# A change to a kernel

A Trainium2 kernel in Tile. Each change is traced through the code before it is run; then its result is given, and at the end why.

## The inputs

From the reference program:

~~~python
D_MODEL = 1024
BATCH = 1
SEQ = 256
DEPTH = 2
GRID_W = 64
CTX_LEN = 256
N_MIXERS = 2
N_HEADS = 16
HEAD_DIM = D_MODEL // N_HEADS
NA_KH = 8
NA_KW = 16
NA_QCB = NA_KW
NA_KCB = 2 * NA_KW
WA_KV_HEADS = 4
WA_GROUPS = N_HEADS // WA_KV_HEADS
WA_WINDOW = 128
WA_BLOCK = 128
D_FF = 2816
FFN_RES = 0.5
ROPE_BASE = 10000.0
N_MOD = 9
ALPHA = (2 * DEPTH) ** 0.25
BETA = (8 * DEPTH) ** -0.25
LN_EPS = 1e-5
NEG_INF = -1e30
N_NA_LAYERS = (DEPTH + 1) // 2
N_WA_LAYERS = DEPTH // 2
SGU_HEADS = 4
SGU_HEAD_DIM = 64
SGU_W = SGU_HEADS * SGU_HEAD_DIM
CHUNK = 128
FNET_GROUPS = 4
FNET_GROUP_DIM = 64
FNET_W = FNET_GROUPS * FNET_GROUP_DIM
MLA_HEADS = 4
QK_NOPE_DIM = 128
QK_ROPE_DIM = 64
QK_DIM = QK_NOPE_DIM + QK_ROPE_DIM
V_DIM = 128
Q_LORA = 256
KV_LORA = 128
MLA_W = MLA_HEADS * V_DIM
Q_BLOCK = 128
ROPE_THETA = 10000.0
OFF_U = 0
OFF_V = OFF_U + SGU_W
OFF_F = OFF_V + SGU_W
OFF_Q = OFF_F + FNET_W
OFF_KV = OFF_Q + Q_LORA
OFF_KR = OFF_KV + KV_LORA
N_EXPERTS = 16
EPS = 1e-6
def setup_inputs(seed=0):
    out = dict(first_inputs(seed))
    for name, value in second_inputs(seed + 1).items():
        if name != "x":
            out[name + "_2"] = value
    return out
def setup_inputs(seed=0):
    import zlib
    import numpy as np
    out = dict(_drawn_inputs(seed))
    spreads = {}
    factors = {'ctx': 3.528,
     'b_mod': 7.356,
     'na_rpb': 8.0,
     'wa_sinks': 8.0,
     'ctx_2': 3.392,
     'b_ada_2': 4.233,
     'sgu_norm_2': 8.0,
     'b_sgu_2': 8.0,
     'q_lora_norm_2': 8.0,
     'kv_lora_norm_2': 8.0,
     'q_norm_2': 8.0,
     'k_norm_2': 8.0}
    for name, (base, spread) in spreads.items():
        noise = np.random.default_rng([zlib.crc32(name.encode()), seed]).standard_normal(out[name].shape)
        drawn = base * np.exp(spread * noise) if base else spread * noise
        out[name] = __import__('jax').numpy.asarray(drawn.astype(out[name].dtype))
    for name, factor in factors.items():
        out[name] = (out[name] * factor).astype(out[name].dtype)
    return out
~~~

## The kernel

This version passes the check below. Parts that the changes do not touch are left out, as marked.

~~~python
from contextlib import ExitStack
import numpy as np
import concourse.bacc as bacc
import concourse.bass as bass
import concourse.tile as tile
from concourse import mybir
from concourse.bass_utils import run_bass_kernel_spmd
F32 = mybir.dt.float32
F32R = mybir.dt.float32r
AF = mybir.ActivationFunctionType
ALU = mybir.AluOpType
AX = mybir.AxisListType.X
P = 128
D = 1024
KT = D // P
NT = 512
HALF = 256
FT = 22
FH = FT // 2
ALPHA = 4.0 ** 0.25
LN_EPS = 1e-5
RMS_EPS = 1e-6
NEG = -1e30
LOWEST = -3e38
QK_SCALE = 192.0 ** -0.5
BLK1 = [(0, l, c) for l in range(2) for c in range(9)]
BLK2 = [(1, l, c) for l in range(2) for c in range(6)]
CHUNKS = BLK1 + BLK2
CI = {c: i for i, c in enumerate(CHUNKS)}
PE_CHUNKS = [(0, 0, 0), (0, 0, 1)]
DV_CHUNKS = [c for c in CHUNKS if c not in PE_CHUNKS]
EARLY = 3
RING = 6, 7, 0, 1, 2, 3, 4, 5
FILLS = [(56, 72), (64, 32)]
def chunk_variants(ch):
    b, l, c = ch
    if l == 1 and ((b == 0 and c > 4) or (b == 1 and c > 1)):
        return (0,)
    return (0, 1)
def is_gate(ch):
    b, l, c = ch
    return c % 3 == 2
def constants():
# ... lines 44 to 52 left out
    out["ropeT"] = np.stack(
        [np.tile(cos64.T, (2, 1)), np.tile(sin64.T, (2, 1))], 1
# ... lines 55 to 80 left out
    out["iota"] = np.tile(np.arange(32, dtype=f), (P, 1))
# ... lines 82 to 89 left out
    def kmajor(w):
        k = w.shape[-2] // P
        w = w.reshape(*w.shape[:-2], k, P, w.shape[-1])
        return np.swapaxes(w, -3, -2)
    def halves(w):
        w = kmajor(w)
        w = w.reshape(*w.shape[:-1], 2, 512)
        return c(np.moveaxis(w, -2, -4))
# ... lines 98 to 177 left out
def build(nc, tc, a, out, es, probe=None, stop=None):
    V, S, G, T = nc.vector, nc.scalar, nc.gpsimd, nc.tensor
    uid = [0]
    def nm(s):
        uid[0] += 1
        return f"{s}_{uid[0]}"
    def pool(name, stack=es, space=None, side="left"):
        kw = {"space": space} if space else {"reuse_waits": "tile", "side": side}
        return stack.enter_context(tc.tile_pool(name=name, bufs=1, **kw))
    cst = pool("cst")
    per = pool("per")
    dn, fb = [None], [None]
    ps = pool("ps", space=bass.MemoryType.PSUM)
# ... lines 191 to 193 left out
    def set_banks(**kw):
        roles.clear()
        roles.update(kw)
    def bank(role):
        ids = roles[role]
        i = turn[role] = (turn.get(role, -1) + 1) % len(ids)
        return ps.tile([P, 512], F32, tag=f"p{ids[i]}", name=nm("p" + role))
    FFN_BANKS = dict(B=(0, 1, 2, 3), A=(4, 5, 6, 7), U0=(4, 5), U1=(6, 7), U2=(0, 1), G=(4, 5), U=(6, 7))
    ATT_BANKS = dict(
        L=(0, 1, 2, 3), B=(0, 1), R=(0, 1), T=(2, 3), A=(4, 5, 6, 7), S=(4, 5, 6), O=(7,),
        U0=(4, 5), U1=(6, 7),
    )
    MIX_BANKS = dict(U0=(4, 5, 6, 7), U1=(4, 5, 6, 7), A=(0, 1, 2, 3), B=(4, 5, 6, 7), H=(4, 5), T=(6, 7), S=(0, 1, 2, 3), O=(4, 5), R=(4, 5), L=(6, 7))
    EXP_BANKS = dict(
        A=(4, 5, 6, 7), B=(0, 1, 2, 3), R=(4, 5, 0, 1), X0=(2, 3), X1=(0, 1),
    )
    set_banks(**FFN_BANKS)
    def const(name, where=None):
        t = (where or cst).tile(list(a[name].shape), F32, name=nm(name))
        nc.sync.dma_start(t, a[name])
        return t
    def mm3(o, lh, ll, rh, rl, start, stop):
        T.matmul(o, lh, rh, start=start, stop=False)
        T.matmul(o, lh, rl, start=False, stop=False)
        T.matmul(o, ll, rh, start=False, stop=stop)
    last_dve = [None]
    ident = const("ident")
    x = [per.tile([P, D], F32, tag=f"x{t}", bufs=1, name=f"x{t}") for t in range(4)]
    mc = cst.tile([P, len(CHUNKS), 2, KT], F32, name="mc")
    def row():
        return dn[0].tile([P, D], F32, tag="raw", bufs=6, name=nm("raw"))
    def raw(src, shape):
        t = row()
        n = int(np.prod(shape))
        v = t[:, :n]
        if len(shape) == 2:
            v = v.rearrange("p (a b) -> p a b", b=shape[1])
        nc.sync.dma_start(v, src)
        return v
    def first_operand():
        new_u()
        uh, ul = uh_ul
        sc = cst.tile([P, 2, KT], F32, tag="affs", bufs=2, name=nm("affs"))
        tags = ["modw", "modw", "modw", "lnr0", "lnr1"]
        bufs = {"modw": 3, "lnr0": 1, "lnr1": 1}
        def modulation(j):
            b = bank("G")[:, :HALF]
            for hf in range(2):
                tag = tags[(2 * j + hf) % 5]
                w = fb[0].tile([P, 4, HALF], F32, tag=tag, bufs=bufs[tag], name=nm("wm"))
# ... lines 244 to 254 left out
            sb = dn[0].tile([P, 512], F32, tag="rt", bufs=2, name=nm("pes"))[:, :HALF]
# ... lines 256 to 265 left out
        def operand(j):
# ... lines 267 to 269 left out
            u32 = dn[0].tile([P, 2, HALF], F32, tag="u32", bufs=2, name=nm("u32"))
# ... lines 271 to 289 left out
    class Dense:
        def __init__(self, stack):
            weights, rest = pool(nm("dw"), stack), pool(nm("dn"), stack)
            self.of = dict.fromkeys(["raw"] + [f"w{i}" for i in range(4)], weights)
            self.rest = rest
        def tile(self, shape, dtype, tag, **kw):
            return self.of.get(tag, self.rest).tile(shape, dtype, tag=tag, **kw)
    def dense(stack):
        dn[0] = Dense(stack)
# ... lines 299 to 304 left out
    silc = fb[0].tile([P, KT, 32], F32, name="silc")
    V.memset(silc, 0.0)
    S.activation(silc[:, :, 0:2], ccol[:, :, 0:2], AF.Silu)
    halfneg = cst.tile([P, 8], F32, name="halfneg")
    last_dve[0] = V.memset(halfneg, -0.5)
    lncol = const("lncol", fb[0])
    zeros = fb[0].tile([P, HALF], F32, name="zeros")
    V.memset(zeros, 0.0)
    cb = {}
    def cond_rows(b):
        for v in range(2):
            t = fb[0].tile([P, D], F32, tag=f"cb{v}", name=nm("cb"))
            nc.scalar.dma_start(t, a["crow"][2 * b + v].partition_broadcast(P))
            S.activation(t, t, AF.Silu)
            cb[(b, v)] = t
    def filler():
        done_rows = set()
        for ch in DV_CHUNKS:
# ... lines 323 to 327 left out
            for j in range(KT):
                w = fb[0].tile([P, D], F32, tag="modw", bufs=3, name=nm("modw"))
                nc.sync.dma_start(w, src[:, j])
                with tc.issue_after(last_dve[0].ins):
                    for v in chunk_variants(ch):
                        junk = fb[0].tile([P, D], mybir.dt.bfloat16, tag="junk", name=nm("junk"))
# ... lines 334 to 347 left out
    def fill(n=1):
        for _ in range(n):
            ch = next(fill_it, None)
            if ch is None:
                if fill_at[0] is not None:
                    fill_done.add(fill_at[0])
                return False
            if fill_at[0] not in (None, ch):
                fill_done.add(fill_at[0])
            fill_at[0] = ch
        return True
    class Pace:
        def __init__(self, total, steps):
            self.total, self.steps, self.at, self.n = total, steps, 0, 0
        def __call__(self, w):
            self.at += w
            while self.n < self.total and self.n * self.steps < self.total * self.at:
                self.n += 1
                fill()
    def need(ch):
        if ch in PE_CHUNKS:
            return
        while ch not in fill_done:
            if not fill():
                break
    def mcol(ch, v, k):
        return mc[:, CI[ch], v, k : k + 1]
    def gate_scratch(ch, nv, role="B"):
        need(ch)
        n = nv * KT
        tb = bank(role)
        T.transpose(tb[:n, :P], mc[:, CI[ch], :nv].rearrange("p v k -> p (v k)"), ident)
        sb = per.tile([2 * KT, P], F32, tag="grs", bufs=1, name=nm("grs"))
        V.tensor_copy(sb[:n], tb[:n, :P])
        scr = dr.tile([nv, KT, P], F32, name=nm("gscr"))
        G.dma_start(scr.rearrange("v a b -> (v a) b"), sb[:n])
        return scr
    def gate_rows(ch, nv, scr=None):
        scr = gate_scratch(ch, nv) if scr is None else scr
        gates = {}
        for v in range(nv):
            gates[v] = per.tile([P, D], F32, tag=f"gate{v}", name=nm("gate"))
            row = scr[v : v + 1].rearrange("o a b -> o (a b)")
            G.dma_start(gates[v], row.to_broadcast([P, D]))
        return gates
    def split(src, on=V):
# ... lines 394 to 396 left out
        w = dn[0].tile([P, 2, 1024], F32R, tag=f"w{i}", bufs=1, name=nm("w"))
# ... lines 398 to 407 left out
    def new_u(n=NT):
        uh_ul[0] = dn[0].tile([P, KT, n], F32R, tag="uh", name=nm("uh"))
        uh_ul[1] = dn[0].tile([P, KT, n], F32R, tag="ul", name=nm("ul"))
    def to_u(src, v, sc, sh, uh, ul, role=None, c0=None):
        c0 = v * HALF if c0 is None else c0
        c1 = c0 + HALF
        for kk in range(KT // 2):
# ... lines 415 to 423 left out
            u32 = dn[0].tile([P, 2, HALF], F32, tag="u32", bufs=2, name=nm("u32"))
            for k2 in range(2):
# ... lines 426 to 428 left out
                )
            ks = slice(2 * kk, 2 * kk + 2)
            V.tensor_copy(uh[:, ks, c0:c1], u32)
            V.tensor_tensor(
                ul[:, ks, c0:c1], u32, uh[:, ks, c0:c1].bitcast(F32), ALU.subtract
            )
    def ffn_affine(b, l, c_sh, ln=None):
        sc = cst.tile([P, 2, KT], F32, tag="affs", bufs=2, name=nm("affs"))
        sh = cst.tile([P, 2, KT], F32, tag="affh", bufs=2, name=nm("affh"))
# ... lines 438 to 447 left out
    def project(units, lhs, toks, evac, tag="A", tail=1, each=None, between=None):
        units = list(units)
        banks = {}
        toks = list(toks)
        if tail == 4 and len(toks) == 2:
            tail = 2
        step = len(toks) // 2 if tail > 1 else 2
        pairs = [toks[i : i + step] for i in range(0, len(toks), step)]
        n_head = max(0, len(units) - tail)
        def run(i, w, ks, ts):
            wh, wl = w
            n = wh.shape[-1]
            for t in ts:
                if i == 0:
                    banks[t] = bank(tag)
                for kk, k in enumerate(ks):
                    lh, ll = lhs(k, t)
                    mm3(
                        banks[t][:, :n],
                        lh,
                        ll,
                        wh[:, kk],
                        wl[:, kk],
                        start=(i == 0 and kk == 0),
                        stop=(i == len(units) - 1 and kk == len(ks) - 1),
                    )
                if i == len(units) - 1:
                    evac(t, banks[t][:, :n])
        for i in range(n_head):
            w, ks = units[i]()
            run(i, w, ks, toks)
            if each:
                each()
        last = [units[i]() for i in range(n_head, len(units))]
        for j, ts in enumerate(pairs):
            if between:
                between(j)
            for i, (w, ks) in enumerate(last):
                run(n_head + i, w, ks, ts)
    def wunits(src, nk, per_split):
        n = int(src.shape[-1])
        def unit(s0, s1):
            return lambda: (split(raw(src[:, s0:s1], (s1 - s0, n))), range(s0, s1))
        return [unit(s0, min(nk, s0 + per_split)) for s0 in range(0, nk, per_split)]
    def residual(gates, coef, alpha, dh, add=G):
        def evac(t, y):
            sl = slice(dh * 512, dh * 512 + 512)
            tmp = dn[0].tile([P, 512], F32, tag="rt", bufs=2, name=nm("rt"))
            V.scalar_tensor_tensor(tmp, y, coef, gates[t // 2][:, sl], ALU.mult, ALU.mult)
            if alpha is None:
                add.tensor_tensor(x[t][:, sl], x[t][:, sl], tmp, ALU.add)
            else:
                V.scalar_tensor_tensor(
                    x[t][:, sl], x[t][:, sl], alpha, tmp, ALU.mult, ALU.add
                )
        return evac
    def ln_tile(t, st):
        mv = per.tile([P, 2], F32, tag="mv", bufs=4, name=nm("mv"))
        V.bn_aggr(mv, st)
        V.tensor_scalar(mv[:, 1:2], mv[:, 1:2], LN_EPS, None, ALU.add)
        root = G.tensor_tensor(mv[:, 1:2], mv[:, 1:2], halfneg[:, 0:1], ALU.pow)
        V.tensor_scalar(x[t], x[t], mv[:, 0:1], mv[:, 1:2], ALU.subtract, ALU.mult)
        return root
    def stats(t, dh, st):
        V.bn_stats(st[:, dh], x[t][:, dh * 512 : dh * 512 + 512])
    def ln_rows(ln):
        r = []
        for j in range(2):
            t = fb[0].tile([P, D], F32, tag=f"lnr{j}", name=nm("lnr"))
            G.dma_start(t, a["lnrow"][ln, j].partition_broadcast(P))
            r.append(t)
        return r
    def ln_finish(t, rows, eng=G):
        eng.tensor_tensor(x[t], x[t], rows[0], ALU.mult)
        eng.tensor_tensor(x[t], x[t], rows[1], ALU.add)
# ... lines 523 to 526 left out
        def part(v):
            roots = [ln_tile(t, sts[t]) for t in (2 * v, 2 * v + 1)]
            to_u(x, v, sc, sh, uh, ul)
            return roots[-1]
        last = part(0)
        def rest():
            with tc.issue_after((part(1) if len(toks) > 2 else last).ins):
                for t in toks:
                    ln_finish(t, rows)
        return rest
    def ffn(l, j, toks, rest, fills, beside=None):
# ... lines 538 to 542 left out
        with ExitStack() as st:
            gp = pool(nm("gp"), st)
            sts = {t: per.tile([P, 2, 6], F32, tag="st", bufs=8, name=nm("st")) for t in toks}
            c_sh = 0 if j == 0 else 6
            gates = None
            for fh in range(2):
# ... lines 549 to 551 left out
                def part(f, w, o, cols):
                    for k in range(KT):
                        mm3(
                            o[:, cols],
                            w[0][:, k],
                            w[1][:, k],
                            uh[:, k, cols],
                            ul[:, k, cols],
                            start=k == 0,
                            stop=k == KT - 1,
                        )
                def finish(f):
                    pa, pv = accs.pop(f)
                    sa = gp.tile([P, NT], F32, tag="sa", bufs=2, name=nm("sa"))
                    S.activation(sa[:, :n], pa[:, :n], AF.Silu)
                    V.tensor_tensor(sa[:, :n], sa[:, :n], pv[:, :n], ALU.mult)
                    gh = gp.tile([P, NT], F32R, tag="gh", bufs=FH, name=nm("gh"))
                    gl = gp.tile([P, NT], F32R, tag="gl", bufs=FH, name=nm("gl"))
                    S.activation(gh[:, :n], sa[:, :n], AF.Copy)
                    V.tensor_tensor(gl[:, :n], sa[:, :n], gh[:, :n].bitcast(F32), ALU.subtract)
                    gts[f % FH] = (gh, gl)
                def weights(f, on=V):
                    return [
                        split(raw(a["ffin"][fi, f, :, i * D : (i + 1) * D], (KT, P)), on)
                        for i in range(2)
                    ]
# ... lines 578 to 597 left out
                elif fh == 0:
                    lead = []
                    for f in fs[:2]:
                        ws = weights(f)
                        accs[f] = (bank("B"), bank("B"))
                        for i in range(2):
                            part(f, ws[i], accs[f][i], slice(0, HALF))
                        lead.append((f, ws))
                    rest()
                    for f, ws in lead:
                        if nv == 2:
                            for i in range(2):
                                part(f, ws[i], accs[f][i], slice(HALF, NT))
                        finish(f)
                    fs = fs[2:]
# ... lines 613 to 625 left out
                    def evac(t, y):
                        res(t, y)
                        if fh == 1:
                            stats(t, dh, sts[t])
# ... lines 630 to 649 left out
    def __init__(self, d):
        self.__dict__.update(d)
def first_block(env):
    e = Env(env)
    nc, a, V, S, G, T, nm, bank, per = e.nc, e.a, e.V, e.S, e.G, e.T, e.nm, e.bank, e.per
# ... lines 655 to 674 left out
    for j in range(2):
        rows.append(e.row())
        nc.scalar.dma_start(rows[j], a["lnrow"][5, j].partition_broadcast(P))
    for t in range(2):
        mv = e.per.tile([P, 2], F32, tag="mv", bufs=4, name=nm("mv"))
# ... lines 680 to 684 left out
def second_context(e):
    for t in (2, 3):
        e.nc.scalar.dma_start(e.x[t], e.a["ctx2"][(t - 2) * P : (t - 1) * P])
    sc, sh = e.ffn_affine(1, 0, 0)
    e.to_u({t: normed(e, e.row(), t) for t in (2, 3)}, 1, sc, sh, *e.uh_ul, role="U2")
    e.mix_affine[0] = sc, sh
def softmax_rows(e, pool, rows, sinks=None, scale=1.0):
    V, S, nm, per = e.V, e.S, e.nm, e.per
    n = len(rows)
    st = per.tile([P, 5, n], F32, tag="sm", bufs=6, name=nm("sm"))
    outs = []
    for i, (s, bias) in enumerate(rows):
        w = int(s.shape[-1])
        p = pool.tile(
# ... lines 699 to 712 left out
        else:
            V.tensor_reduce(m, s, AX, ALU.max)
        outs.append(p)
    V.tensor_scalar(st[:, 1], st[:, 0], -scale, None, ALU.mult)
    for i, ((s, bias), p) in enumerate(zip(rows, outs)):
        S.activation(p, s if bias is None else p, AF.Exp, bias=st[:, 1, i : i + 1],
                     scale=scale, accum_out=st[:, 3, i : i + 1])
# ... lines 720 to 728 left out
def transpose_probs(e, pt, outs, nkb):
    V, S, T = e.V, e.S, e.T
    for qt, p in enumerate(outs):
        b = e.bank("T").rearrange("p (a b) -> p a b", a=4)
        for kb in range(nkb):
            T.transpose(b[:, kb], p[:, kb * P : kb * P + P], e.ident)
        cp = V.tensor_copy if qt == 0 else S.copy
        cp(pt[:, :, qt * P : qt * P + P], b[:, :nkb])
ROWS = [slice(0, 64), slice(64, 128)]
def head_parts(e, pool, src, tag, scale, keys, bufs=1):
    V, S, nm = e.V, e.S, e.nm
    n = int(src.shape[-1])
    def tile(i):
        return pool.tile([P, n], F32R, tag=f"{tag}{i}", bufs=bufs, name=nm("hp"))
    hi = [tile(j) for j in range(2)]
    lo = tile(2) if keys else None
    for j in range(2):
        r, o = ROWS[j], ROWS[1 - j]
        S.activation(hi[j][r], src[r], AF.Copy, scale=scale)
        h = hi[j][r].bitcast(F32)
        if keys:
            V.tensor_copy(hi[j][o], hi[j][r])
            V.tensor_tensor(lo[r], src[r], h, ALU.subtract)
        else:
            V.scalar_tensor_tensor(hi[j][o], src[r], scale, h, ALU.mult, ALU.subtract)
    return hi, lo
def attend_rows(e, pool, q, k, bias, sinks, with_ctx):
    T = e.T
    kh, kl = k
    def dot(b, j, qc, kc):
        r = ROWS[j]
        T.matmul(b, q[j][:, qc], kh[j][:, kc], start=True, stop=False)
        T.matmul(b, q[j][r, qc], kl[r, kc], start=False, stop=True)
    lat, sk = [], []
    for j in range(2):
        for qt in range(2):
            b = e.bank("S")
            dot(b, j, slice(qt * P, qt * P + P), slice(0, NT))
            lat.append((b, bias(j, qt)))
            sk.append(sinks(j) if sinks else None)
    jobs = [(softmax_rows(e, pool, lat, sk if sinks else None), 0, 4)]
    if with_ctx:
        ctx = []
        for j in range(2):
            b = e.bank("S").rearrange("p (a b) -> p a b", a=2)
            for qt in range(2):
                c0 = HALF + qt * P
                dot(b[:, qt], j, slice(c0, c0 + P), slice(HALF, NT))
                ctx.append((b[:, qt], None))
        jobs.append((softmax_rows(e, pool, ctx), 2, 2))
    return jobs
def attend_values(e, jobs, v, vcol, o):
    T = e.T
    rs = ROWS
    for outs, k0, nkb in jobs:
        pts = []
        for j in range(2):
            pt = e.fb[0].tile([P, 4, HALF], F32, tag="modw", bufs=3, name=e.nm("pt"))
            transpose_probs(e, pt[:, :nkb], outs[2 * j : 2 * j + 2], nkb)
            pts.append(pt)
        c = slice(0, HALF) if k0 == 0 else slice(HALF, NT)
        for kb in range(nkb):
            for j in range(2):
                T.matmul(
                    o[rs[j], c], v[k0 + kb][:, vcol(j)], pts[j][:, kb],
                    start=kb == 0, stop=kb == nkb - 1, tile_position=(0, 64 * j),
                )
def head_outputs(e, pool, n):
    oh, ol = e.uh_ul
    kept = pool.tile([P, KT - 1, n], F32, name=e.nm("kept"))
    def split(k, o):
        e.S.activation(oh[:, k, :n], o, AF.Copy)
        e.V.tensor_tensor(ol[:, k, :n], o, oh[:, k, :n].bitcast(F32), ALU.subtract)
    def take(k, o):
        if k >= KT - 1:
            split(k, o)
            return
        e.V.tensor_copy(kept[:, k], o)
        if k == KT - 2:
            for i in range(KT - 1):
                split(i, kept[:, i])
    return take
def neighborhood(e, rest):
    nc, a, V, S, G, T, nm, per = e.nc, e.a, e.V, e.S, e.G, e.T, e.nm, e.per
    uh, ul = e.uh_ul
    with ExitStack() as st:
        pool = e.pool(nm("na"), st)
        take = head_outputs(e, pool, NT)
        def lhs(k, t):
            return uh[:, k, t * P : t * P + P], ul[:, k, t * P : t * P + P]
        def values(dh):
            v = [pool.tile([P, 512], F32, tag=f"v{t}", name=nm("v")) for t in range(4)]
            e.project(
                e.wunits(a["nav"][dh], KT, 2), lhs, range(4),
                lambda t, y: S.copy(v[t], y),
            )
            return v
        vals, qks, rows = {}, {}, {}
        def qk_weights(hp):
            return [
                e.split(e.raw(a["naqk"][hp, :, i * D : (i + 1) * D], (KT, P)))
                for i in range(2)
            ]
        def products(b, w, c):
            for k in range(KT):
                e.mm3(b[:, c], w[0][:, k], w[1][:, k], uh[:, k, c], ul[:, k, c],
                      k == 0, k == KT - 1)
        def close_qk(hp, bs):
            q = head_parts(e, pool, bs[0], "q", 0.125, False)[0]
            qks[hp] = q, head_parts(e, pool, bs[1], "k", 1.0, True)
        def project_qk(hp):
            ws = qk_weights(hp)
            bs = [e.bank("B") for _ in range(2)]
            for i in range(2):
                products(bs[i], ws[i], slice(0, NT))
            close_qk(hp, bs)
        def score(hp):
            bt = e.fb[0].tile([P, 2, 2, HALF], F32, tag=f"lnr{hp % 2}", name=nm("nab"))
            for rq in range(4):
                nc.scalar.dma_start(
                    bt[64 * (rq % 2) : 64 * (rq % 2) + 64, rq // 2],
                    a["nabias"][:, 2 * hp : 2 * hp + 2, 3 - rq : 7 - rq],
                )
            q, k = qks.pop(hp)
            rows[hp] = attend_rows(e, pool, q, k, lambda j, qt: bt[:, qt, j], None, True)
        def finish(hp):
            o = e.bank("O")
            attend_values(
                e, rows.pop(hp), vals[hp // 4],
                lambda j: slice((2 * (hp % 4) + j) * 64, (2 * (hp % 4) + j) * 64 + 64), o,
            )
            take(hp, o)
        lead = []
        for hp in range(2):
            ws = qk_weights(hp)
            bs = [e.bank("L") for _ in range(2)]
            for i in range(2):
                products(bs[i], ws[i], slice(0, HALF))
            lead.append((ws, bs))
        rest()
        for hp, (ws, bs) in enumerate(lead):
            for i in range(2):
                products(bs[i], ws[i], slice(HALF, NT))
            if hp == 0:
                close_qk(0, bs)
        vals[0] = values(0)
        score(0)
        for hp in range(KT):
            if hp == 0:
                close_qk(1, lead[1][1])
            elif hp + 1 < KT:
                project_qk(hp + 1)
            if hp == 4:
                vals[1] = values(1)
            finish(hp)
            if hp + 1 < KT:
                score(hp + 1)
    return close_attention(e, 0, a["nao"], uh, ul, range(4))
def close_attention(e, l, wo, oh, ol, toks):
    gates = e.gate_rows((0, l, 5), len(toks) // 2)
    sts = {t: e.per.tile([P, 2, 6], F32, tag="st", bufs=8, name=e.nm("st")) for t in toks}
    def lhs(k, t):
        return oh[:, k, t * P : t * P + P], ol[:, k, t * P : t * P + P]
    for dh in range(2):
        res = e.residual(gates, 1.0, ALPHA, dh)
        def evac(t, y):
            res(t, y)
            e.stats(t, dh, sts[t])
        e.project(e.wunits(wo[dh], KT, 2), lhs, toks, evac, tail=4 if dh else 1)
    return sts
def window(e, rest):
    nc, a, V, S, G, T, nm, per = e.nc, e.a, e.V, e.S, e.G, e.T, e.nm, e.per
    uh, ul = e.uh_ul
    with ExitStack() as st:
        pool = e.pool(nm("wa"), st)
        v = [pool.tile([P, HALF], F32, name=nm("v")) for _ in range(4)]
        take = head_outputs(e, pool, HALF)
        rope = pool.tile([P, 2, HALF], F32, name=nm("rope"))
        nc.scalar.dma_start(rope, a["ropeT"])
        rot = pool.tile([P, P], F32, name=nm("rot"))
        nc.scalar.dma_start(rot, a["rot"])
        mask = pool.tile([P, 2, HALF], F32, name=nm("mask"))
        nc.scalar.dma_start(mask, a["wamask"])
        sink = pool.tile([P, 16], F32, name=nm("sink"))
        nc.scalar.dma_start(sink, a["sinks"][0].partition_broadcast(P))
        def lhs(k, t):
            return uh[:, k, t * P : t * P + P], ul[:, k, t * P : t * P + P]
        def evac(t, y):
            S.copy(v[t], y)
        def roped(b, n):
            t = e.dn[0].tile([P, NT], F32, tag="rt", bufs=2, name=nm("roped"))[:, :n]
            S.copy(t, b[:, :n])
            rb = e.bank("R")
            T.matmul(rb[:, :HALF], rot, t[:, :HALF], start=True, stop=True)
            tmp = pool.tile([P, HALF], F32, tag="rtmp", bufs=2, name=nm("rtmp"))
            V.tensor_tensor(tmp, rb[:, :HALF], rope[:, 1], ALU.mult)
            V.tensor_tensor(t[:, :HALF], t[:, :HALF], rope[:, 0], ALU.mult)
            V.tensor_tensor(t[:, :HALF], t[:, :HALF], tmp, ALU.add)
            return t
        ks, qs, rows = [], {}, {}
        def tile_weights(m):
            return e.split(e.raw(a["waqk"][m // 2, :, (m % 2) * D : (m % 2 + 1) * D], (KT, P)))
        def products(b, w, c):
            for k in range(KT):
                e.mm3(b[:, c], w[0][:, k], w[1][:, k], uh[:, k, c], ul[:, k, c],
                      k == 0, k == KT - 1)
        def project_tile(m):
            w = tile_weights(m)
            b = e.bank("B")
            products(b, w, slice(0, HALF))
            qs[m - 2] = head_parts(e, pool, roped(b, HALF), "q", 0.125, False, 2)[0]
        def score(i):
            rows[i] = attend_rows(
                e, pool, qs.pop(i), ks[i // 4], lambda j, qt: mask[:, qt],
                lambda j: sink[:, 2 * i + j : 2 * i + j + 1], False,
            )
        def finish(i):
            o = e.bank("O")
            attend_values(
                e, rows.pop(i), v,
                lambda j: slice((2 * (i // 4) + j) * 64, (2 * (i // 4) + j) * 64 + 64), o,
            )
            take(i, o[:, :HALF])
        lead = []
        for m in range(4):
            lead.append((tile_weights(m), e.bank("L")))
            products(lead[m][1], lead[m][0], slice(0, HALF))
        rest()
        for m in range(2):
            w, b = lead[m]
            products(b, w, slice(HALF, NT))
            ks.append(head_parts(e, pool, roped(b, NT), f"k{m}", 1.0, True))
        for m in range(2):
            qs[m] = head_parts(e, pool, roped(lead[2 + m][1], HALF), "q", 0.125, False, 2)[0]
        e.project(e.wunits(a["wav"], KT, 4), lhs, range(4), evac)
        score(0)
        for i in range(KT):
            if i + 2 < KT:
                project_tile(i + 4)
            if i + 1 < KT:
                score(i + 1)
            finish(i)
    return close_attention(e, 1, a["wao"], uh, ul, range(2))
def rms_scale(e, src, n, dst=None, junk=None):
    V, S, G, nm, per = e.V, e.S, e.G, e.nm, e.per
    r = per.tile([P, 1], F32, tag="rms", bufs=8, name=nm("rms")) if dst is None else dst
    S.activation(junk, src, AF.Square, accum_out=r)
    V.tensor_scalar(r, r, 1.0 / n, RMS_EPS, ALU.mult, ALU.add)
    G.tensor_tensor(r, r, e.halfneg[:, 0:1], ALU.pow)
    return r
def second_block(env):
    e = Env(env)
    nc, a, V, S, G, T, nm, per = e.nc, e.a, e.V, e.S, e.G, e.T, e.nm, e.per
    x = e.x
    e.nprob = {512: 4, 256: 4}
    for l in range(2):
        with ExitStack() as es:
            early = e.pool(nm("early"), es, side="right") if l else None
            e.nprob[256] = 2 + 2 * (1 - l)
            with ExitStack() if l else e.dense_first as ds:
                if l:
                    e.dense(ds)
                scr, started = mixers(e, l, early)
            experts(e, l, early, scr, started)
        if e.stop in (f"e{l}", f"ec{l}"):
            break
def local(e, pool, name):
    t = pool.tile(list(e.a[name].shape), F32, name=e.nm(name))
    e.nc.scalar.dma_start(t, e.a[name])
    return t
def normed(e, xh, t):
    r = rms_scale(e, e.x[t], D, junk=xh)
    e.V.tensor_scalar(xh, e.x[t], r, None, ALU.mult)
    return xh
def rope_rows(e, pool, z, tt):
    V, nm = e.V, e.nm
    zv = z.rearrange("p h (a b c) -> p h a b c", a=2, b=2)
    tmp = e.dn[0].tile([P, 4, 4, 32], F32, tag="u32", bufs=2, name=nm("rope"))
    tv = tmp.rearrange("p w h (a c) -> p w h a c", a=2)
    for pa in range(2):
        cs = [
            e.ropeM[:, tt, i, pa][:, None, :].to_broadcast([P, 4, 16]) for i in range(2)
        ]
        x1, x2 = zv[:, :, pa, 0], zv[:, :, pa, 1]
        V.tensor_tensor(tv[:, 0, :, pa], x1, cs[0], ALU.mult)
        V.tensor_tensor(tv[:, 1, :, pa], x2, cs[1], ALU.mult)
        V.tensor_tensor(tv[:, 2, :, pa], x1, cs[1], ALU.mult)
        V.tensor_tensor(tv[:, 3, :, pa], x2, cs[0], ALU.mult)
    V.tensor_tensor(zv[:, :, :, 0], tv[:, 0], tv[:, 1], ALU.subtract)
    V.tensor_tensor(zv[:, :, :, 1], tv[:, 2], tv[:, 3], ALU.add)
def mixers(e, l, early):
    nc, a, V, S, G, T, nm, per = e.nc, e.a, e.V, e.S, e.G, e.T, e.nm, e.per
    x = e.x
    e.set_banks(**e.MIX_BANKS)
    full = range(4) if l == 0 else range(2)
    nv = len(full) // 2
    with ExitStack() as st:
        pool = e.pool(nm("mx"), st, side="right")
        e.dftn = local(e, pool, "dftn")
        e.dftd = local(e, pool, "dftd")
        e.ropeM = local(e, pool, "ropeM")
        if l == 0:
            sc, sh = e.mix_affine[0]
            us = [[u[:, :, v * HALF : v * HALF + HALF] for u in e.uh_ul] for v in range(2)]
        else:
            sc, sh = e.ffn_affine(1, l, 0)
            e.new_u(HALF)
            both = early.tile([P, 2, KT, HALF], F32R, tag="big", bufs=EARLY, name=nm("uc"))
            us = [e.uh_ul, [both[:, 0], both[:, 1]]]
        def rows_of(v, place):
            with e.tc.high_priority():
                return {t: normed(e, place(t), t) for t in (2 * v, 2 * v + 1)}
        def operand(v):
            xh = rows_of(v, lambda t: e.row()) if l else first_rows
            with e.tc.high_priority():
                e.to_u(xh, v, sc, sh, *us[v], c0=0)
        if l == 0:
            first_rows = rows_of(
                0, lambda t: per.tile([P, D], F32, tag=f"gate{t}", name=nm("row"))
            )
        norm = pool.tile([P, 256], F32, name=nm("sgun"))
        nc.scalar.dma_start(norm, a["sgun"][l].partition_broadcast(P))
        qkn = pool.tile([P, 2, 192], F32, name=nm("qkn"))
        nc.scalar.dma_start(qkn, a["qkn"][l].partition_broadcast(P))
        wsgu = pool.tile([P, 4, P], F32, name=nm("wsgu"))
        nc.scalar.dma_start(wsgu, a["wsgu"][l])
        bsgu = pool.tile([P, 4], F32, name=nm("bsgu"))
        nc.scalar.dma_start(bsgu, a["bsgu"][:, l])
        qlora = pool.tile([P, 2], F32, name=nm("qlora"))
        nc.scalar.dma_start(qlora, a["qlora"][:, l])
        kvlora = pool.tile([P, 1], F32, name=nm("kvlora"))
        nc.scalar.dma_start(kvlora, a["kvlora"][:, l : l + 1])
        def lhs(k, t):
            c = slice(t % 2 * P, t % 2 * P + P)
            return tuple(u[:, k, c] for u in us[t // 2])
        gel, fr = {}, {}
        def evac_a(t, y):
            g = pool.tile([P, 512], F32, tag="prob512", bufs=e.nprob[512], name=nm("gel"))
            S.activation(g, y, AF.Gelu_apprx_tanh)
            gel[t] = g
        def evac_b(t, y):
            f = pool.tile([P, 256], F32, tag="prob256", bufs=e.nprob[256], name=nm("fr"))
            V.tensor_copy(f, y)
            fr[t] = f
        cq = pool.tile([P, 2, nv * HALF], F32, name=nm("cq"))
        ckv = pool.tile([P, NT], F32, name=nm("ckv"))
        krs, kss = {}, {}
        def evac_c(t, y):
            w = e.dn[0].tile([P, 512], F32, tag="rt", bufs=2, name=nm("cw"))[:, :448]
            kr = pool.tile([P, 64], F32, tag="kr", bufs=4, name=nm("kr"))
            ks = pool.tile([P, 1], F32, tag="ks", bufs=4, name=nm("ks"))
            S.activation(w[:, 384:], y[:, 384:], AF.Square, accum_out=ks)
            V.tensor_copy(kr, y[:, 384:])
            krs[t], kss[t] = kr, ks
            parts = [(256, 384, 128, 2)]
            if t in full:
                parts = [(0, 256, 256, 0)] + parts
            b = e.bank("T")
            for c0, c1, n, slot in parts:
                r = rms_scale(e, y[:, c0:c1], n, junk=w[:, c0:c1])
                V.tensor_scalar(w[:, c0:c1], y[:, c0:c1], r, None, ALU.mult)
                for i in range((c1 - c0) // P):
                    T.transpose(
                        b[:, (slot + i) * P : (slot + i + 1) * P],
                        w[:, c0 + i * P : c0 + (i + 1) * P], e.ident,
                    )
            tok = slice(t * P, t * P + P)
            if t in full:
                for i in range(2):
                    V.tensor_scalar(
                        cq[:, i, tok], b[:, i * P : i * P + P], qlora[:, i : i + 1],
                        None, ALU.mult,
                    )
            V.tensor_scalar(ckv[:, tok], b[:, 256:384], kvlora, None, ALU.mult)
        order = [2, 3, 0, 1]
        held = []
        def between(j):
            if l or j:
                operand(1 - j)
            if j:
                for t, y in held:
                    evac_c(t, y)
        e.project(
            e.wunits(a["winc"][l], KT, 2), lhs, order,
            lambda t, y: evac_c(t, y) if t < 2 else held.append((t, y)), tail=4, between=between,
        )
        wuq = [e.raw(a["wuq"][l, :, k], (768,)) for k in range(2)]
        wukv = e.raw(a["wukv"][l], (D,))
        cat = []
        def to_cat(k, cols, src):
            w = int(src.shape[-1])
            S.activation(cat[0][:, k, cols], src, AF.Copy)
            V.tensor_tensor(
                cat[1][:, k, cols], src, cat[0][:, k, cols].bitcast(F32), ALU.subtract
            )
        qT = pool.tile([P, 6, nv * HALF], F32, name=nm("qT"))
        kT = pool.tile([P, 6, NT], F32, name=nm("kT"))
        vals, spare = {}, [None]
        def heads(t, nope, ropes, rope_ss, gain, dstT, rope_src):
            nv4 = nope.rearrange("p (h d) -> p h d", h=4)
            z = pool.tile([P, 768], F32, tag="z", bufs=2, name=nm("z"))
            zn = z[:, :512].rearrange("p (h d) -> p h d", h=4)
            zr = z[:, 512:].rearrange("p (h d) -> p h d", h=4)
            ss = per.tile([P, 2, 4], F32, tag="ss", bufs=4, name=nm("ss"))
            S.activation(z[:, :512], nope, AF.Square)
            V.tensor_reduce(ss[:, 0], zn, AX, ALU.add)
            if rope_src is None:
                S.activation(z[:, 512:], ropes, AF.Square)
                V.tensor_reduce(ss[:, 1], zr, AX, ALU.add)
                V.tensor_tensor(ss[:, 0], ss[:, 0], ss[:, 1], ALU.add)
            else:
                V.tensor_scalar(ss[:, 0], ss[:, 0], rope_ss, None, ALU.add)
            V.tensor_scalar(ss[:, 0], ss[:, 0], 1.0 / 192, RMS_EPS, ALU.mult, ALU.add)
            G.tensor_tensor(ss[:, 0], ss[:, 0], e.halfneg[:, 0:4], ALU.pow)
            for h in range(4):
                V.scalar_tensor_tensor(
                    zn[:, h], nv4[:, h], ss[:, 0, h : h + 1], qkn[:, gain, :P],
                    ALU.mult, ALU.mult,
                )
                rs = rope_src if rope_src is not None else ropes[:, h * 64 : h * 64 + 64]
                V.scalar_tensor_tensor(
                    zr[:, h], rs, ss[:, 0, h : h + 1], qkn[:, gain, P:],
                    ALU.mult, ALU.mult,
                )
            if t < 2:
                rope_rows(e, pool, zr, t)
            for g in range(2):
                b = e.bank("T")
                for i in range(3):
                    s = 3 * g + i
                    T.transpose(b[:, i * P : i * P + P], z[:, s * P : s * P + P], e.ident)
                S.copy(
                    dstT[:, 3 * g : 3 * g + 3, t * P : t * P + P],
                    b[:, :384].rearrange("p (i c) -> p i c", i=3),
                )
        def head_tile(t):
            tok = slice(t * P, t * P + P)
            kn, kvv = e.bank("H"), e.bank("H")
            T.matmul(kn, ckv[:, tok], wukv[:, :512], start=True, stop=True)
            T.matmul(kvv, ckv[:, tok], wukv[:, 512:], start=True, stop=True)
            if l == 0:
                vt = pool.tile([P, 512], F32, tag="vt", bufs=4, name=nm("vt"))
            else:
                if t % 2 == 0:
                    spare[0] = per.tile([P, D], F32, tag=f"x{2 + t // 2}", bufs=1, name=nm("vt"))
# ... lines 1174 to 1186 left out
        def sgu(t):
            g = gel[t]
            vn = e.dn[0].tile([P, 256], F32, tag="u32", bufs=2, name=nm("vn"))
# ... lines 1190 to 1192 left out
            for h in range(4):
                T.matmul(
                    zb[:, h * 64 : h * 64 + 64], wsgu[:, h], vn[:, h * 64 : h * 64 + 64],
                    start=True, stop=True,
                )
            for h in range(4):
# ... lines 1199 to 1207 left out
        def dft(v, m):
# ... lines 1209 to 1215 left out
            ab = e.dn[0].tile([P, 2, 256], F32, tag="u32", bufs=2, name=nm("ab"))
# ... lines 1217 to 1222 left out
        def score(h, v):
            rp, rr = 4 + h // 2, slice(64 * (h % 2), 64 * (h % 2) + 64)
            keys = slice(0, NT) if v == 0 else slice(HALF, NT)
            nk = 512 if v == 0 else 256
            sc = []
            for qt in range(2):
                tok = slice((2 * v + qt) * P, (2 * v + qt + 1) * P)
                b = e.bank("S")
                T.matmul(b[:, :nk], qT[:, h, tok], kT[:, h, keys], start=True, stop=False)
                T.matmul(b[:, :nk], qT[rr, rp, tok], kT[rr, rp, keys], start=False, stop=True)
                sc.append((b[:, :nk], None))
            rows[(h, v)] = softmax_rows(e, pool, sc, scale=QK_SCALE)
        def values(h, v):
            nkb = 4 - 2 * v
            where, tag = (per, f"gate{h % 2}") if l else (pool, "pt")
            pt = where.tile([P, D], F32, tag=tag, bufs=2 - l, name=nm("pt"))
# ... lines 1239 to 1268 left out
        def lhs2(k, t):
            return tuple(c[:, k, t * P : t * P + P] for c in cat)
        for dh in range(2):
# ... lines 1272 to 1275 left out
            if dh == 0:
                route_half(
                    e, started[0], *started[3:], 0,
                    lambda v, kk: e.dn[0].tile([P, 2, HALF], F32, tag="u32", bufs=2, name=nm("u")),
                )
    return later, started
def experts(e, l, early, scr, started):
# ... lines 1283 to 1287 left out
    with ExitStack() as st:
        slots = [e.pool(nm("big"), st) for _ in range(6 if l else 8)]
# ... lines 1290 to 1293 left out
        def room(kind, i, shape, dtype):
            p = px if kind == "xs" else pool
            return p.tile([P] + shape, dtype, tag=f"{kind}{i}", bufs=1, name=nm(kind))
        gcol = [pool.tile([P, 4], F32, name=nm("gcol")) for _ in range(nv)]
        def big(src, cuts=1):
            where = ring[turn[0] % len(ring)]
            turn[0] += 1
            t = where.tile([P, 4096], F32, tag="big", bufs=ring.count(where), name=nm("big"))
            n = 4096 // cuts
            for i in range(cuts):
                nc.sync.dma_start(t[:, i * n : i * n + n], src[:, i * n : i * n + n])
            return t
        def gate_up(g, before=None):
# ... lines 1307 to 1331 left out
        for g in range(4):
# ... lines 1333 to 1335 left out
            for v in range(nv):
                hd = pool.tile([P, 512], F32, tag="row", bufs=rows, name=nm("hd"))
# ... lines 1338 to 1342 left out
                h = pool.tile([P, 4, P], F32, tag=f"hT{v}", bufs=1, name=nm("hT"))
                V.tensor_copy(h.rearrange("p a b -> p (a b)"), b)
                hT.append(h)
            for dh in range(2):
                py = [e.bank("B") for _ in range(nv)]
# ... lines 1348 to 1361 left out
                for v in reversed(range(nv)):
                    gc = gcol[v][:, g : g + 1]
                    yh = pool.tile([P, 512], F32R, tag="row", bufs=rows, name=nm("yh"))
                    yl = pool.tile([P, 512], F32R, tag="row", bufs=rows, name=nm("yl"))
# ... lines 1366 to 1369 left out
                    for tt in range(2):
                        b = e.bank("B")
                        lt = selT[v][:, g, tt * P : tt * P + P]
                        T.matmul(b, lt, yh, start=True, stop=False)
                        T.matmul(b, lt, yl, start=False, stop=True)
                        t = 2 * v + tt
                        tmp = pool.tile([P, 512], F32, tag="row", bufs=rows, name=nm("tmp"))
# ... lines 1377 to 1380 left out
def route_start(e, l, nv, pool):
    a, V, T, nm = e.a, e.V, e.T, e.nm
    sc, sh = e.ffn_affine(1, l, 3)
    z = pool.tile([P, 768], F32, tag="z", bufs=2, name=nm("wrt"))
# ... lines 1385 to 1389 left out
    base = e.per.tile([P, 2, 16], F32, tag="base", bufs=1, name=nm("base"))
    shift = e.mc[:, CI[(1, l, 3)]]
    for v in range(nv):
        prod = e.dn[0].tile([P, 2, HALF], F32, tag="u32", bufs=2, name=nm("prod"))
# ... lines 1394 to 1399 left out
    flat = base.rearrange("p v c -> p (v c)")[:, : 16 * nv]
    T.matmul(bb[:, : 16 * nv], ones, flat, start=True, stop=True)
    V.tensor_copy(flat, bb[:, : 16 * nv])
    return sc, sh, base, [e.bank("L") for _ in range(nv)], wrt, scaled
# ... lines 1404 to 1430 left out
def choose(e, p2, l, nv, room, xs, selT, gcol, started):
# ... lines 1432 to 1436 left out
    ones = p2.tile([P, P], F32, name=nm("ones"))
# ... lines 1438 to 1444 left out
    rms = p2.tile([P, nv, 2], F32, name=nm("rms"))
# ... lines 1446 to 1453 left out
    logit = p2.tile([P, nv, 2, 16], F32, name=nm("logit"))
# ... lines 1455 to 1466 left out
    mx = p2.tile([P, 3, nv, 2], F32, name=nm("mx"))
# ... lines 1468 to 1472 left out
    aff = p2.tile([P, 2, 2, 16], F32, name=nm("aff"))
# ... lines 1474 to 1486 left out
    top = p2.tile([32, 8], F32, name=nm("top"))
# ... lines 1488 to 1496 left out
    mask = p2.tile([P, 2, 32], F32, name=nm("mask"))
# ... lines 1498 to 1500 left out
    for tt in range(2):
        o = pb[:, tt * 32 : tt * 32 + 32]
        if tt:
            T.matmul(o, ones, mask[:, 0], start=True, stop=False)
        T.matmul(o, upper, mask[:, tt], start=tt == 0, stop=True)
    pos = p2.tile([P, 2, 32], F32, name=nm("pos"))
    pf = pos.rearrange("p t c -> p (t c)")
    V.tensor_scalar(pf, flat, -1000.0, 1000.0, ALU.mult, ALU.add)
    V.tensor_tensor(pf, pf, pb[:, :64], ALU.add)
    def exact(kp, later=None):
        for v in range(nv):
            p = parts[(v, kp)] = room("xs", 4 * v + kp, [2, 4, P], F32R)
            for tt in range(2):
                r = rms[:, v, tt : tt + 1]
                xt = x[2 * v + tt][:, kp * HALF : kp * HALF + HALF]
                xt = xt.rearrange("p (a b) -> p a b", a=2)
                hi, lo = p[:, :, 2 * tt], p[:, :, 2 * tt + 1]
                S.activation(hi, xt, AF.Copy, scale=r)
                with e.tc.issue_after(later) if later else ExitStack():
                    V.scalar_tensor_tensor(lo, xt, r, hi.bitcast(F32), ALU.mult, ALU.subtract)
    exact(0)
    for v in range(nv):
        for tt in range(2):
            s = p2.tile([P, 16, 32], F32R, tag="sel", bufs=2 * nv, name=nm("sel"))
# ... lines 1525 to 1529 left out
    def gather(v, kp):
        bs = []
        for k2 in range(2):
            b = e.bank(f"X{v}")
            for i in range(4):
                T.matmul(
                    b, parts[(v, kp)][:, k2, i], sel[(v, i // 2)], start=i == 0, stop=i == 3,
                )
            bs.append(b)
        dst = xs[(v, kp)] = room("xs", 4 * v + kp, [2, 512], F32)
        for k2, b in enumerate(bs):
# ... lines 1541 to 1547 left out
    def back(v):
        selT[v] = room("selT", v, [4, 256], F32R)
        for g in range(4):
# ... lines 1551 to 1558 left out
            gt = p2.tile([P, 16], F32, tag="gt", bufs=2, name=nm("gt"))
            V.tensor_tensor(gt, gb[:, :16], own[:, g], ALU.mult)
            V.tensor_reduce(gcol[v][:, g : g + 1], gt, AX, ALU.add)
    def finish():
        for v in range(nv):
            back(v)
    return gather, finish
def kernel(**inputs):
    a = lay_out({k: np.asarray(v) for k, v in inputs.items()})
    nc = bacc.Bacc("TRN2", target_bir_lowering=False, num_devices=1)
    aps = {
        k: nc.dram_tensor("in_" + k, v.shape, F32, kind="ExternalInput").ap()
        for k, v in a.items()
    }
    out = nc.dram_tensor("out", (256, D), F32, kind="ExternalOutput").ap()
# ... lines 1574 to 1579 left out
~~~

## The check

Each version is built for the chip and then run in the instruction-level simulator with its race detector on. The run must end, and the outputs must be finite and agree with the reference within bounds. A version can fail by a data race, a semaphore race, a deadlock, NaN or inf, wrong values, a read of memory that it has not written, or a refusal by the build. The simulator fills memory that was never written with NaN and refuses most reads of bytes that still belong to an earlier tile. Tile gives a tile its slot at its first write; tiles of one tag take their slots in the order in which the code first writes them, while other ready work may be reordered; a deadlock over slots is found when the kernel is built.

## Change 1, to the kernel above

~~~diff
--- before.py
+++ after.py
@@ -949,9 +949,9 @@
                 lambda j: slice((2 * (i // 4) + j) * 64, (2 * (i // 4) + j) * 64 + 64), o,
             )
             take(i, o[:, :HALF])
-        lead = []
-        for m in range(4):
-            lead.append((tile_weights(m), e.bank("L")))
+        lead = {}
+        for m in (2, 3, 0, 1):
+            lead[m] = tile_weights(m), e.bank("L")
             products(lead[m][1], lead[m][0], slice(0, HALF))
         rest()
         for m in range(2):
~~~

### Trace

1. The only hunk is in `window`. `lead` becomes a dict, and the first-half loop runs over (2, 3, 0, 1) instead of 0..3. It touches the order in which `tile_weights(m)` takes raw rows and `w{i}` tiles, and the order in which `e.bank("L")` hands out PSUM tags p0..p3. Shapes, column slices and `waqk` indices are unaltered.

2. Do the later lookups still resolve? `w, b = lead[m]` runs for m = 0, 1 and `lead[2 + m][1]` for 2, 3. All four keys are present, and `lead[m][1], lead[m][0]` passes bank then weights as `products(b, w, c)` expects. Each m keeps its own weights with its own bank, so values are unmixed.

3. Weights: four `split` calls occupy four `w` tiles (the body of `split` is left out; four tags w0..w3 are visible in `Dense`). Weights for m = 2, 3 are last read in the first-half products. Weights for m = 0, 1 are last read in the second-half products after `rest()`. The next weights come with `e.project(e.wunits(a["wav"] ...))`, after all of those. No weight tile is awaited before its last reader.

4. Which banks does L give? `turn` persists per role. In the printed code L is drawn before `window` only in `neighborhood`: two hp times two banks, four draws, leaving the index at 3. `route_start` draws L only later. `L=(0, 1, 2, 3)`, so the first draw here is p0. Before the change: m=0 p0, m=1 p1, m=2 p2, m=3 p3. After it: m=2 p0, m=3 p1, m=0 p2, m=1 p3.

5. `rest()` writes the second token half of `uh`/`ul`. Its transposes sit in left-out lines of `to_u`; the roles U0 and U1 are banks 4..7, apart from the four held leads. The held columns 0..255 are first-half results of m=0 and m=1 in p2 and p3, and the second half writes columns 256..511 of the same tiles. Each column range has its own start group; the start clears bits in the bank and not data, and the first half is already stopped, so it stays intact. That matches the Trainium skill's "PSUM" page on the zero region.

6. Next question: what does `roped` take while m=2 and m=3 still wait to be read? For m=0, `S.copy(t, b[:, :n])` reads p2 into the first "rt" tile, t0. Then `rb = e.bank("R")` with `R=(0, 1)` yields p0 or p1, and `T.matmul(rb[:, :HALF], rot, ...)` is its first write. Either tag has `bufs=1` and is held by lead[2] or lead[3]. The readers of those tiles are the `S.copy` calls in `roped(lead[2 + m][1], HALF)`, which the code reaches only after both k iterations. So the matmul waits for a copy that comes later in the program.

7. Can that later copy run ahead, since other ready work may be reordered? Its destination is "rt" with `bufs=2`. Tiles of the tag take slots in code order: t0 for m=0, t1 for m=1, t2 for m=2. t2 needs t0 or t1 released. t0 is released only after `V.tensor_tensor(t[:, :HALF], t[:, :HALF], tmp, ALU.add)` and the reads in `head_parts`; `tmp` is computed from `rb`, which has no slot. t1 is in the same position: its own `rb` takes the other of p0 and p1, behind the earlier R tile or lead[3].

8. The cycle is closed: rb of m=0 waits for lead[2] or lead[3] to be freed; freeing needs t2 or t3 written; t2 needs t0 or t1 freed; t0 needs rb of m=0, and t1 needs rb of m=1. The starting phase of R does not matter, as both of its banks are held.

9. With the old order the same place is open: p0 and p1 held lead[0] and lead[1]. The copy of lead[0] frees p0 for the first `rb`, and lead[1] is likewise copied before the second.

10. Remaining places: `e.bank("B")` in `project_tile` (p0, p1) and T (p2, p3) come after all leads are consumed, so they add nothing. No new operand form appears.

11. The only fault found is the slot cycle between the PSUM tags p0/p1 and the two "rt" slots. It arises on every schedule, since slots of a tag go in code order. The forecast is that the build will find a deadlock over slots in `window`, before any values are computed.

Verdict before the run: it deadlocks (chance of passing: 4 in 100).

### Result

The version deadlocked.

~~~text
DeadlockException: Deadlock detected!
Tile affs_2857_15900 (needed by I-15902, InstTensorScalarPtr from kernel.py::440) is waiting for a slot of tag 'affs' of pool 'cst' (bufs=2); all of that tag's slots are held by affs_2235_12462, affs_2564_14453.
Tile affh_2858_15901 (needed by I-15903, InstTensorCopy from kernel.py::442) is waiting for a slot of tag 'affh' of pool 'cst' (bufs=2); all of that tag's slots are held by affh_2236_12463, affh_2565_14454.
Tile pR_2000_11202 (needed by I-11203, InstMatmult from kernel.py::922) is waiting for a slot of tag 'p0' of pool 'ps' (bufs=1); all of that tag's slots are held by pL_1979_11003.
Tile w_2135_11927 (needed by I-11928, InstActivation from kernel.py::402) is waiting for a slot of tag 'w2' of pool 'dw_2' (bufs=1); all of that tag's slots are held by w_2039_11443.
Tile roped_2011_11258 (needed by I-11259, InstTensorCopy from kernel.py::920) is waiting for a slot of tag 'rt' of pool 'dn_3' (bufs=2); all of that tag's slots are held by roped_1999_11200, roped_2005_11241.
Tile pR_2006_11243 (needed by I-11244, InstMatmult from kernel.py::922) is waiting for a slot of tag 'p1' of pool 'ps' (bufs=1); all of that tag's slots are held by pL_1982_11033.
Tile w_2159_12048 (needed by I-12049, InstActivation from kernel.py::402) is waiting for a slot of tag 'w3' of pool 'dw_2' (bufs=1); all of that tag's slots are held by w_2063_11564.
Tile w_2212_12308 (needed by I-12309, InstActivation from kernel.py::402) is waiting for a slot of tag 'w0' of pool 'dw_2' (bufs=1); all of that tag's slots are held by w_2087_11685.
Tile w_2216_12327 (needed by I-12328, InstActivation from kernel.py::402) is waiting for a slot of tag 'w1' of pool 'dw_2' (bufs=1); all of that tag's slots are held by w_2111_11806.
[cut]
~~~

## Trying a fix

Steps 6 to 8 found this fault. pR_2000 lacks p0, held by pL_1979 (lead[2]); pR_2006 lacks p1, held by pL_1982 (lead[3]). roped_2011 lacks "rt", held by roped_1999 and roped_2005. The message is cut. Leads 0 and 1 must own p0 and p1.

~~~diff
--- before.py
+++ after.py
@@ -951,6 +951,7 @@
             take(i, o[:, :HALF])
         lead = {}
+        banks = [e.bank("L") for _ in range(4)]
         for m in (2, 3, 0, 1):
-            lead[m] = tile_weights(m), e.bank("L")
+            lead[m] = tile_weights(m), banks[m]
             products(lead[m][1], lead[m][0], slice(0, HALF))
         rest()
~~~

Drawing the four banks before the loop gives m=0 to 3 the tags p0 to p3, so copying lead[0] and lead[1] frees the two R banks. Projection still runs in the order 2, 3, 0, 1. The number of L draws and all space totals stay the same, and a slot is taken only at the first write. The remaining risk is a hidden fault from the permuted weight tiles, whose last readers still precede the `wav` matmuls; it looks small. Chance of passing: 93 in 100.

The patched version passed the check.

The run confirms that the slot cycle is gone and that no other fault shows in the check; the patched version was not run on a chip. The patch cures the fault: p0 and p1, the R banks, are emptied of leads 0 and 1 by copies into the first two "rt" tiles. That leads 0 and 1 "must own p0 and p1" says more than is needed. If p0, which the first R tile takes, could be emptied by a copy into one of those two tiles, the first "rt" tile would come free and the third could follow. The 2, 3, 0, 1 projection order stays. Given up is only the changed bank assignment, since every lead returns to its earlier bank. The patch adds no wait of its own.

## Why change 1 failed

The deciding rule is one slot per `p` tag and two for `rt`, given in code order: the two "rt" slots must not both be held by tiles that wait for banks which only copies into later "rt" tiles can empty. It comes from the code, the message and the stated check. Before the change, lead[0] and lead[1] held p0 and p1 and were copied out first, which protected the same `roped` lines.

On a chip. The build stops while the instructions are being ordered, so no program exists and nothing reaches a chip.

The trace in hindsight. Steps 6 to 8 decided it, and the message names the same tags and the same chain. Its first R tile is on p0, which settles the "p0 or p1" left open in step 6; step 8 is right that either start deadlocks. Step 7 is loose where it puts the second R tile "behind the earlier R tile or lead[3]": R alternates between two banks, so the second R tile does not wait on the first, and the message shows it waiting for p1, held by lead[3]. Step 5 rested on left-out lines of `to_u` for the banks that `rest()` uses, and step 3 on the left-out body of `split`; the deadlock depends on neither. The patched version keeps the new loop order, so its pass supports step 3's reading that no weight tile is awaited before its last reader. It supports step 5's reading that the held halves stay intact only with m=0 and m=1 in p0 and p1, not in the p2 and p3 that step 5 names.

To carry over. When the order in which held PSUM tiles are drawn changes, list which bank each now holds. Then check that the copy which empties a bank the helper asks for can still get its SBUF slot while the tiles that wait for such banks hold theirs.
